# A change to a kernel

A Trainium2 kernel in raw Bass. Each change is traced through the code before it is run; then its result is given, and at the end why.

## The inputs

From the reference program:

~~~python
D_MODEL = 2048
BATCH = 1
SEQ = 512
DEPTH = 1
DEC_BATCH = 8
DEC_SEQ = 16
PAST_LEN = 128
CHUNK = 64
N_PREV_CHUNKS = 8
BAND_PAST = N_PREV_CHUNKS * CHUNK
BAND = BAND_PAST + CHUNK
C_CONV = D_MODEL // 2
C_ATTN = D_MODEL - C_CONV
HEAD_DIM = 64
N_HEADS = C_ATTN // HEAD_DIM
CONV_WIDTH = 31
REL_CLIP = 256
N_KEYS = 128
N_EXPERTS = N_KEYS * N_KEYS
PEER_HEADS = 8
PEER_TOPK = 16
D_KEY = 256
D_HALF = D_KEY // 2
PEER_BLOCK = 128
N_IN = 2 * C_CONV + 3 * C_ATTN
EPS = 1e-6
kernel_name = 'hybrid_conv_bandattn_peer_stream_step'
_drawn_inputs = setup_inputs
def setup_inputs(seed: int = 0) -> dict:
    key = jax.random.key(seed)
    ks = jax.random.split(key, 24)
    f32 = jnp.float32
    def nrm(k, shape, s):
        return s * jax.random.normal(k, shape, f32)
    cache_len = min(BAND_PAST, PAST_LEN)
    return {
        'x_prompt': nrm(ks[0], (BATCH, SEQ, D_MODEL), 1.0),
        'x_sample': nrm(ks[1], (DEC_BATCH, DEC_SEQ, D_MODEL), 1.0),
        'c_prompt': nrm(ks[2], (BATCH, D_MODEL), 1.0),
        'c_sample': nrm(ks[3], (DEC_BATCH, D_MODEL), 1.0),
        'cache_conv': nrm(ks[4], (DEPTH, DEC_BATCH, CONV_WIDTH - 1, C_CONV), 0.5),
        'cache_attn_k': nrm(ks[5], (DEPTH, DEC_BATCH, cache_len, N_HEADS, HEAD_DIM), 1.0),
        'cache_attn_v': nrm(ks[6], (DEPTH, DEC_BATCH, cache_len, N_HEADS, HEAD_DIM), 1.0),
        'norm1_g': 1.0 + nrm(ks[7], (DEPTH, D_MODEL), 0.05),
        'norm2_g': 1.0 + nrm(ks[8], (DEPTH, D_MODEL), 0.05),
        'w_ada': nrm(ks[9], (DEPTH, D_MODEL, 6 * D_MODEL), 0.5 * D_MODEL ** -0.5),
        'b_ada': nrm(ks[10], (DEPTH, 6 * D_MODEL), 0.02),
        'w_in': nrm(ks[11], (DEPTH, D_MODEL, N_IN), D_MODEL ** -0.5),
        'w_dw': nrm(ks[12], (DEPTH, CONV_WIDTH, C_CONV), CONV_WIDTH ** -0.5),
        'b_dw': nrm(ks[13], (DEPTH, C_CONV), 0.02),
        'conv_ln_g': 1.0 + nrm(ks[14], (DEPTH, C_CONV), 0.05),
        'conv_ln_b': nrm(ks[15], (DEPTH, C_CONV), 0.02),
        'rel_bias_table': nrm(ks[16], (DEPTH, N_HEADS, 2 * REL_CLIP + 1), 0.3),
        'w_out': nrm(ks[17], (DEPTH, D_MODEL, D_MODEL), D_MODEL ** -0.5),
        'w_pq': nrm(ks[18], (DEPTH, D_MODEL, PEER_HEADS * D_KEY), D_MODEL ** -0.5),
        'sub_keys': nrm(ks[19], (DEPTH, 2, N_KEYS, D_HALF), D_HALF ** -0.5),
        'u_experts': nrm(ks[20], (DEPTH, N_EXPERTS, D_MODEL), D_MODEL ** -0.5),
        'v_experts': nrm(ks[21], (DEPTH, N_EXPERTS, D_MODEL), 0.5),
        'final_g': 1.0 + nrm(ks[22], (D_MODEL,), 0.05),
    }
def setup_inputs(seed=0):
    import zlib
    import numpy as np
    out = dict(_drawn_inputs(seed))
    spreads = {}
    factors = {'norm2_g': 2.868,
     'b_dw': 6.945,
     'conv_ln_g': 5.151,
     'conv_ln_b': 8.0,
     'rel_bias_table': 4.572}
    for name, (base, spread) in spreads.items():
        noise = np.random.default_rng([zlib.crc32(name.encode()), seed]).standard_normal(out[name].shape)
        drawn = base * np.exp(spread * noise) if base else spread * noise
        out[name] = __import__('jax').numpy.asarray(drawn.astype(out[name].dtype))
    for name, factor in factors.items():
        out[name] = (out[name] * factor).astype(out[name].dtype)
    return out
~~~

## The kernel

This version passes the check below. Parts that the changes do not touch are left out, as marked.

~~~python
import concourse.bass as bass
from concourse import mybir
from contextlib import ExitStack
def hybrid_encoder_step(nc, ins, outs):
    F32 = mybir.dt.float32
    U32 = mybir.dt.uint32
    ALU = mybir.AluOpType
    ACT = mybir.ActivationFunctionType
    AX = mybir.AxisListType
    P = 128
    D = 2048
    KT = D // P
# ... lines 13 to 15 left out
    TP = 4
    T = TP + 1
# ... lines 18 to 30 left out
    NRING = 4
# ... lines 32 to 37 left out
    TX = 2
    TY = T - TX
    NX, NY = TX * P, TY * P
    NPY = NP - NX
    PW = 512
    PAIR = 2 * P
    ctx = ExitStack()
    with ctx:
        def sem(name):
            return ctx.enter_context(nc.semaphore(name))
        R0 = ctx.enter_context(nc.sbuf_tensor("R0", [P, NRING * KT * BW], F32))
        RB = ctx.enter_context(nc.sbuf_tensor("RB", [P, 32880], F32))
        MS = ctx.enter_context(nc.sbuf_tensor("MS", [P, 3776], F32))
        PB = [ctx.enter_context(nc.psum_tensor(f"bank{i}", [P, 512], F32)) for i in range(8)]
        def rb(a, n, p=P):
            return RB[0:p, a:a + n]
# ... lines 54 to 57 left out
        ring = R0[:, :].rearrange("p (s k n) -> p s k n", s=NRING, k=KT)
# ... lines 59 to 64 left out
        modT = misc(32 * 16).rearrange("p (k c) -> p k c", c=16)
        A1T = misc(16 * 16).rearrange("p (k c) -> p k c", c=16)
        prmT = misc(64)
# ... lines 68 to 75 left out
        part = sm[:, 24:44].rearrange("p (t c) -> p t c", c=4)
        ssq, rs, tmpa = sm[:, 0:5], sm[:, 8:13], sm[:, 16:21]
        nmax = sm[:, 44:50].rearrange("p (b n) -> p b n", b=2)
        esum = sm[:, 52:58].rearrange("p (b n) -> p b n", b=2)
# ... lines 80 to 86 stand in the diff
        junk1 = rb(18432, D)
        ccx = rb(18432, 2 * CC, 120).rearrange("p (h n) -> p h n", h=2)
        xt = [rb(KB + t * D, D) if t < TX else rb(UB + (t - TX) * D, D) for t in range(T)]
        ext = rb(24576, EXT, NH)
        hTX = rb(0, KT * NX).rearrange("p (k n) -> p k n", k=KT)
        hTY = rb(HY, KT * NY).rearrange("p (k n) -> p k n", k=KT)
        UPW, USW = CTX + NP, CTX + NS
        uP = rb(UB, CT * UPW).rearrange("p (c n) -> p c n", c=CT)
        uS = rb(UB + CT * UPW, CT * NB * USW).rearrange("p (c b n) -> p c b n", c=CT, b=NB)
        conv_out = rb(KB, CT * NT).rearrange("p (c n) -> p c n", c=CT)
        kT = rb(KB, CT * NT).rearrange("p (c n) -> p c n", c=CT)
        catX = rb(CX, KT * NX).rearrange("p (k n) -> p k n", k=KT)
        catY = rb(CY, KT * NY).rearrange("p (k n) -> p k n", k=KT)
# ... lines 100 to 107 left out
        ost = rb(29696, 2048).rearrange("p (b n) -> p b n", b=2)
# ... lines 109 to 117 left out
        vP = rb(HY + 4736, 2 * T * P).rearrange("p (b t n) -> p b t n", b=2, t=T)
        kC = rb(UB, 1024).rearrange("p (s n) -> p s n", s=NB)
        vC = rb(UB + 1024, 2048).rearrange("p (b s n) -> p b s n", b=2, s=NB)
        kCT = rb(UB + 3072, 2048).rearrange("p (b s n) -> p b s n", b=2, s=NB)
        qX = rb(UB + 5120, 1024).rearrange("p (s n) -> p s n", s=NB)
        qXd = bass.AP(tensor=qX.tensor, offset=qX.offset, ap=[list(qX.ap)[0], [P + NS, NB], [1, NS]])
# ... lines 124 to 129 stand in the diff
        n2Y = B2Y[0]
        h2TX = rb(UB, KT * NX).rearrange("p (k n) -> p k n", k=KT)
        h2TY = rb(CY, KT * NY).rearrange("p (k n) -> p k n", k=KT)
        q2s = VS.rearrange("p (b n) -> p b n", b=2)
# ... lines 134 to 162 left out
        turned = [late(3 * P).rearrange("p (o t) -> p o t", o=3) for i in range(2)]
# ... lines 164 to 196 left out
        s_small, s_x, s_cc, s_ext = sem("small_in"), sem("x_in"), sem("conv_cache_in"), sem("ext_saved")
        s_bada = sem("b_ada_in")
        s_const, s_pool = sem("consts"), sem("pool_chain")
        s_silu, s_setT, s_setE = sem("cond_silu"), sem("setup_transposed"), sem("setup_copied")
        mod_done, mod_free, mod_saved = sem("mod_done"), sem("mod_free"), sem("mod_saved")
        s_modT, s_A1 = sem("mod_transposed"), sem("A1_ready")
        s_sq, s_v1, s_r1, s_xn = sem("sumsq"), sem("var_ready"), sem("sqrt_ready"), sem("xn_ready")
        xT_done, xT_act, xT_dve = sem("xT_done"), sem("xT_copied_act"), sem("xT_copied_dve")
# ... lines 205 to 226 left out
        o_done, o_free = sem("wout_done"), sem("wout_free")
        s_h2, s_h2T, s_h2E = sem("h2_ready"), sem("h2_T"), sem("h2_copied")
        q_done, q_read, s_s, s_se = sem("q2_done"), sem("q2_read"), sem("key_scores"), sem("key_scores_read")
# ... lines 230 to 243 left out
        s_x1t = [sem(f"x1_saved_{t}") for t in range(T)]
# ... lines 245 to 253 left out
        class Chain:
            def __init__(self, eng, s):
                self.eng, self.s, self.n, self.base = eng, s, 0, 0
            def mark(self, ins):
                ins.then_inc(self.s, 1)
                self.n += 1
            def sync(self):
                self.eng.wait_ge(self.s, self.base + self.n)
            def link(self, ins):
                self.mark(ins)
                self.sync()
# ... lines 265 to 282 left out
        def _(sp):
            def load(name, j, col):
                sp.dma_start(ring[:, j], wv[name][:, :, bass.ds(col, BW)]).then_inc(w_in_s[j], 16)
# ... lines 286 to 308 left out
            def load_x_half(m, name, slot, at):
                half = m % 2
                sp.dma_start(wide[:, slot], wv[name][:, half * 8:half * 8 + 8, at:at + PW]).then_inc(w_in_s[slot], 16)
# ... lines 312 to 345 left out
            def load_pq(m):
                sp.dma_start(ring[:, m % 2], wv["w_pq"][:, :, m * BW:(m + 1) * BW]).then_inc(w_q[m % 2], 16)
            for m in range(NPH):
# ... lines 349 to 352 left out
                else:
                    sp.wait_ge(q_done, 2 * m - 2)
# ... lines 355 to 359 left out
            def block_used(b):
# ... lines 361 to 366 left out
                else:
                    sp.wait_ge(q_done, 16 + 4 * (b - 9))
            def load_quarter(n, name, at):
# ... lines 370 to 375 left out
                sp.dma_start(quad[:, q], wv[name][:, 4 * q:4 * q + 4, at:at + PW]).then_inc(w_in_s[q], 16)
# ... lines 377 to 379 left out
            def values_out(j):
                for t in range(TY):
# ... lines 382 to 384 left out
                    sp.dma_start(dst[:, j * PW:(j + 1) * PW], vstY[v]).then_inc(s_vsty[v % 2], 16)
            for n in range(24):
                if n in (0, 2):
                    sp.wait_ge(q_done, 14 + n)
# ... lines 389 to 391 left out
                if 19 <= n < 22:
                    i = n - 15
                    sp.wait_ge(s_oE, i - 1)
                    sp.dma_start(kvo["k", 0][i - 2] if i < 6 else kvo["k", 1], ost[:, i % 2]).then_inc(s_osty[i % 2], 16)
# ... lines 396 to 427 left out
            for t in range(TX, TP):
                sp.dma_start(x1[t], xp[t]).then_inc(s_x5, 16)
            sp.dma_start(x1[TP], xs).then_inc(s_x5, 16)
            spread(g1Y, 2, s_g1)
            spread(A2Y, 4, s_sc2)
            sp.dma_start(n2Y, rows(ins["norm2_g"].tensor, [[0, P]], D)).then_inc(s_n2, 16)
# ... lines 434 to 438 left out
            def x1_out(j, cols):
                for t in range(TX, T):
                    sp.wait_ge(o_free, 4 + 8 + 3 * j + t - TX + 1)
                    sp.dma_start(x1_d[t][:, cols], x1[t][:, cols]).then_inc(s_x1t[t], 16)
# ... lines 443 to 447 left out
            for t in range(TX, T):
                sp.wait_ge(s_h2, t + 1)
                sp.dma_start(h2_d[t], x1[t]).then_inc(s_h2s, 16)
            for b in range(11, 14):
                load_block(b, "w_pq", (b - 10) * PW)
            sp.wait_ge(q_done, 32)
# ... lines 454 to 462 left out
            def finals():
                sp.dma_start(g2b, rows(mod_d, [[0, P]], D, 5 * D)).then_inc(s_fin, 16)
                sp.dma_start(fgb, rows(ins["final_g"].tensor, [[0, P]], D)).then_inc(s_fin, 16)
# ... lines 466 to 497 left out
            sp.wait_ge(s_yst, 16 * T)
        @block.gpsimd
        def _(pool):
            ch = Chain(pool, s_pool)
            dma = pool.dma_start
            dma(cnd[0:1, :], ins["c_prompt"]).then_inc(s_small, 16)
            dma(cnd[1:NCND, :], ins["c_sample"]).then_inc(s_small, 16)
# ... lines 505 to 510 stand in the diff
            dma(mrow, rows(ins["b_ada"].tensor, [[0, NCND]], 2 * D)).then_inc(s_bada, 16)
            dma(mrow2, rows(ins["b_ada"].tensor, [[0, NCND]], 4 * D, 2 * D)).then_inc(s_bada, 16)
            ch.link(pool.memset(ident, 0.0))
            pool.affine_select(out=ident, in_=ident, compare_op=ALU.not_equal, fill=1.0, base=0,
# ... lines 515 to 517 left out
            ch.link(pool.memset(blockmask, 0.0))
            ch.link(pool.affine_select(out=bm, in_=bm, compare_op=ALU.is_ge, fill=FAR, base=0,
# ... lines 520 to 522 left out
            for t in range(TP):
                dma(xt[t], xp[t]).then_inc(s_x, 16)
            dma(xt[TP], xs).then_inc(s_x, 16)
            dma(outs["new_conv_sample"].rearrange("l b k c -> (l b) k c")[:, 0:CTX - NS, :],
                ins["cache_conv"].rearrange("l b k c -> (l b) k c")[:, NS:CTX, :]).then_inc(s_cso, 16)
            pool.wait_ge(s_sq, 5)
            ccv = ins["cache_conv"].rearrange("l (h b) k c -> (l h) (b k) c", h=2)
            for h in range(2):
                dma(ccx[:, h], ccv[h]).then_inc(s_cc, 16)
            pool.wait_ge(s_setE, 2)
            dma(ext_d[:, 0, :], ext).then_inc(s_ext, 16)
            pool.wait_ge(mod_free, 4 + NM)
            dma(mod_d[:, 2 * D:], mrow2).then_inc(mod_saved, 16)
            pool.wait_ge(s_ext, 16)
            dma(ext_d[:, 1:, :], ext_d[:, 0:1, :].to_broadcast([NH, P - 1, EXT])).then_inc(s_ext, 16)
            for v in range(2 * TX):
                j, t = divmod(v, TX)
                pool.wait_ge(z_free, 2 + 16 + v + 1)
                dma(kvo["v", 0][t][:, j * PW:(j + 1) * PW], vst[v]).then_inc(s_vst[v], 16)
            def rows_stored(i):
                if i < 2:
                    pool.wait_ge(s_oE, i + 1)
                if i == 0:
                    dma(outs["new_conv_prompt"].rearrange("l o k c -> (l o k) c"), ost[0:CTX, 0]).then_inc(s_ost[0], 16)
                elif i == 1:
                    for b in range(NB):
                        dma(outs["new_conv_sample"].rearrange("l b k c -> (l b) k c")[b, CTX - NS:, :],
                            ost[NS * b:NS * b + NS, 1]).then_inc(s_ost[1], 16)
                else:
                    dma(kvo["k", 0][i - 2], ost[:, i % 2]).then_inc(s_ost[i % 2], 16)
# ... lines 553 to 556 left out
            def first_values(hp):
# ... lines 558 to 560 left out
                dma(vPX[:, pb], kvo["v", 0].rearrange("t p n -> p t n")[:, 0:TX, cs]).then_inc(s_vx[pb], 16)
            for hp in range(NH // 2):
# ... lines 563 to 565 left out
                if hp == 1:
# ... lines 567 to 569 left out
                    dma(g1X, rows(mod_d, [[0, P]], D, 2 * D)).then_inc(s_g1x, 16)
                    dma(A2X, rows(mod_d, [[0, P]], D, 4 * D)).then_inc(s_sc2x, 16)
                    dma(B2X, rows(mod_d, [[0, P]], D, 3 * D)).then_inc(s_sh2x, 16)
                    dma(n2X, rows(ins["norm2_g"].tensor, [[0, P]], D)).then_inc(s_n2x, 16)
            pool.wait_ge(pv_done, NH)
            for t in range(TX):
                dma(x1[t], xp[t]).then_inc(s_x5x, 16)
# ... lines 577 to 583 left out
            for j, cols in ((2, slice(0, 3 * PW)), (3, slice(3 * PW, D))):
                for t in range(TX):
                    pool.wait_ge(o_free, 4 + 2 * j + t + 1)
                    dma(x1_d[t][:, cols], x1[t][:, cols]).then_inc(s_x1t[t], 16)
            pool.wait_ge(s_h2E, 4 * TX)
            pool.iota(iota_u, pattern=[[1, TOPK]], base=0, channel_multiplier=0).then_inc(s_iota, 1)
            def gather(dst, table, T_, c, signal):
                pool.sem_inc(pool_passed, 1)
                pool.indirect_dma_start(dst, None, table,
                                        bass.IndirectOffsetOnAxis(ap=expert[T_ % 2][:, c:c + 1], axis=0)).then_inc(signal, 16)
# ... lines 594 to 607 left out
            pool.wait_ge(s_h2, TX)
# ... lines 609 to 633 left out
            for i in range(2):
                pool.wait_ge(s_vsty[i], 16 * 3)
        @block.tensor
        def _(pe):
# ... lines 638 to 645 stand in the diff
            for h in range(2):
                t = tr(PB[6][:, h * P:(h + 1) * P], skn[:, h], P)
            t.then_inc(s_setT, 1)
            pe.wait_ge(s_silu, 1)
            for k in range(KT):
                t = tr(PB[7][:, 9 * k:9 * k + 9], cnd[:, k * P:(k + 1) * P], NCND)
            t.then_inc(s_setT, 1)
            pe.wait_ge(s_setE, 6)
            def modulate(n, b, slot):
                pe.wait_ge(mod_free, n + 1)
                for k in range(KT):
                    g = k % 4
                    m = pe.matmul(PB[4 + b][32 * g:32 * g + NCND, 0:BW], cT[:, k, :],
                                  ring[:, slot, k, :], start=(k < 4), stop=(k >= KT - 4))
                m.then_inc(mod_done, 1)
            def turn_mods(m):
# ... lines 662 to 664 left out
                t.then_inc(s_modT, 1)
            def turn_x(g0, g1):
                pe.wait_ge(s_xn, T)
                for g in range(g0, g1):
                    if g >= 3:
                        pe.wait_ge(xT_act, g - 2)
                    for i in range(4):
                        src = xt[i][:, g * P:(g + 1) * P] if g < KT else xt[TP][:, (4 * (g - KT) + i) * P:][:, 0:P]
                        t = tr(PB[g % 3][:, i * P:(i + 1) * P], src, P)
                    t.then_inc(xT_done, 1)
            def turn_conv_cache():
                pe.wait_ge(s_cc, 32)
                pe.wait_ge(xT_act, KT + 4)
                for c2 in range(4):
                    if c2 == 3:
                        pe.wait_ge(cc_E, 1)
                    for i in range(4):
                        c, h = 2 * c2 + i // 2, i % 2
                        t = tr(PB[c2 % 3][:, i * 120:(i + 1) * 120], ccx[:, h, c * P:(c + 1) * P], 120)
                    t.then_inc(cc_T, 1)
            for n in range(NM1):
                pe.wait_ge(w_in_s[n % 4], 16 * (n // 4 + 1))
                for i in range(2):
                    k = 2 * (n % 8) + i
                    for m in range(4):
                        mm = pe.matmul(PB[4 + n // 8][32 * m:32 * m + NCND, :], cT[:, k, :],
                                       tall[:, n % 4, i, m * PW:(m + 1) * PW], start=(k == 0), stop=(k == KT - 1))
                mm.then_inc(mod_done, 1)
                if 7 <= n < 12:
                    turn_x(4 * (n - 7), 4 * (n - 6))
                if n == 12:
                    turn_conv_cache()
                    for m in range(4, 8):
# ... lines 698 to 705 stand in the diff
                    w = weights[:, k]
                    for i, src in enumerate(srcs):
                        m = pe.matmul(PB[2 * par + i][:, 0:src.shape[-1]], w, src[:, k],
                                      start=(k == 0), stop=(k == KT - 1))
                m.then_inc(signal, 1)
            pe.wait_ge(cc_E, 4)
            def glu_and_modulation(i, first):
                for b in range(2):
                    pe.wait_ge(w_in_s[b], i * 16 + 16 * 5)
                    for c in range(2):
                        pe.wait_ge(z_free, i * 4 + (2 * b + c + 1))
                        project((hTX, hTY), ring[:, b, :, c * P:(c + 1) * P], c, z_done, first and b == c == 0)
# ... lines 718 to 746 left out
            def channel_sum(bank, src, wait, used):
                for c in range(CT):
# ... lines 749 to 751 left out
                    m = pe.matmul(PB[bank + 1][:, 0:P], mean_w, src(c)[:, NP:NT], start=(c == 0), stop=(c == CT - 1))
# ... lines 753 to 762 left out
            for m in range(2):
                for half in range(2):
                    first_rows(m, half)
            first_rows(2, 0)
# ... lines 767 to 776 stand in the diff
            first_rows(4, 1)
            pe.wait_ge(s_tE, 4)
            channel_sum(6, lambda c: ysq[:, c % 2], s_ysq, s_ysq_used)
            first_rows(5, 0)
            first_rows(5, 1)
            pe.wait_ge(s_lnv, 1)
            for u in range(4):
                j, t = divmod(u, TX)
                pe.wait_ge(z_free, 2 + 24 + u + 1)
                turn_rows(4 + u, ost[:, t, j * PW:(j + 1) * PW], 4 + u)
            def rows_out(i):
                if i >= 1:
                    pe.wait_ge(s_oE, i if i == 1 else i - 2)
                for c in range(CT):
                    src = (uL[:, c] if i == 0 else uC[:, c] if i == 1
# ... lines 792 to 806 left out
            def first_turn(h):
# ... lines 808 to 813 left out
                tr(PB[2 + b][:, 2 * P:3 * P], sPX[:, b, 1, 128:256], P).then_inc(pt_ready, 1)
# ... lines 815 to 834 left out
            def turn_h2(t, x):
                pe.wait_ge(s_h2, t + 1)
                for q in range(4):
                    for i in range(4):
                        k = 4 * q + i
                        m = tr(PB[4 * (t % 2) + q][:, i * P:(i + 1) * P], x[:, k * P:(k + 1) * P], P)
                    m.then_inc(s_h2T, 1)
# ... lines 842 to 850 left out
            def key_queries(G, src, tiles):
                for n in range(16):
                    m, c = divmod(n, 2)
                    if c == 0:
# ... lines 855 to 861 stand in the diff
                        if n == 1:
                            key_scores(G, 1, tiles)
                key_scores(G, 15, tiles)
            pe.wait_ge(s_cat, CT)
            pe.wait_ge(pv_read, NH)
            for j in range(4):
                for half in range(2):
                    weights_in(half)
                    for t in range(TX):
                        v = TX * j + t
                        if half == 0:
                            pe.wait_ge(o_free, v + 1)
                        m = half_rows(catX, half, half, t, v % 4)
                        if half:
                            m.then_inc(o_done, 1)
                        elif t == TX - 1:
                            m.then_inc(w_used, 1)
# ... lines 879 to 886 stand in the diff
            def quarter_columns(src, q, c, bank):
                for i in range(4):
                    m = pe.matmul(PB[bank][:, 0:NY], quad[:, q, i, c * P:(c + 1) * P], src[:, 4 * q + i],
                                  start=(q + i == 0), stop=(q + i == 6))
                return m
            def quarter_rows(src, q, t, bank):
                for i in range(4):
                    m = pe.matmul(PB[bank][:, :], src[:, 4 * q + i, t * P:(t + 1) * P], quad[:, q, i, :],
# ... lines 895 to 946 left out
            def turn_weights(h):
# ... lines 948 to 958 left out
                tr(PB[5][:, 0:P], sS[:, b, P:2 * P], P).then_inc(pt_ready, 1)
# ... lines 960 to 987 left out
            for j in range(4):
                for q in range(4):
                    weights_in(q)
                    for t in range(TY):
                        v = j * TY + t
                        if q == 0 and v >= 6:
                            pe.wait_ge(o_free, 4 + 8 + v - 5)
# ... lines 995 to 999 left out
            pe.wait_ge(o_free, 4 + 8 + 12)
            for t in range(TX, T):
                if t == TX + 1:
                    pe.wait_ge(s_sq, 2 * T)
                if t == TX + 2:
                    pe.wait_ge(s_h2E, 4 * (TX + 1))
                turn_h2(t, x1[t])
            pe.wait_ge(s_h2E, 4 * T)
            for b in range(4):
                for q in range(4):
                    weights_in(q)
                    for c in range(4):
# ... lines 1012 to 1015 left out
                        if q == 3:
                            m.then_inc(q_done, 1)
# ... lines 1018 to 1043 left out
            def dense(pair):
                pe.wait_ge(w_read, 64 * (pair + 1))
                for i in range(NKEY):
                    slot, landed = v_slot(pair, i)
                    pe.wait_ge(v_piece[slot], landed)
                    for h in range(2):
                        for q in range(4):
                            x = pe.matmul(PB[4 * h + q][:, :], W[:, i, h * P:(h + 1) * P],
                                          vring[slot][:, q * PW:(q + 1) * PW], start=(i == 0), stop=(i == NKEY - 1))
# ... lines 1053 to 1056 left out
                for t in (2 * pair, 2 * pair + 1):
                    turn_picks(t)
                for t in (2 * pair, 2 * pair + 1):
                    scatter_tokens(t)
                dense(pair)
# ... lines 1062 to 1068 stand in the diff
                if t >= 1:
                    act.wait_ge(s_sq, t)
                A(junk1, xt[t], ACT.Square, accum_out=ssq[:, t:t + 1]).then_inc(s_sq, 1)
            act.wait_ge(s_v1, 1)
            A(rs, tmpa, ACT.Sqrt).then_inc(s_r1, 1)
            act.wait_ge(s_setE, 6)
            for g in range(KT + 4):
                act.wait_ge(xT_done, g + 1)
                if g < KT:
                    A(hTX[:, g], PB[g % 3][:, 0:NX], ACT.Copy)
                    A(hTY[:, g, 0:NPY], PB[g % 3][:, NX:NP], ACT.Copy).then_inc(xT_act, 1)
                else:
                    A(hTY[:, 4 * (g - KT):4 * (g - KT) + 4, NPY:NY], PB[g % 3][:, :].rearrange("p (k n) -> p k n", k=4),
                      ACT.Copy).then_inc(xT_act, 1)
            act.wait_ge(s_A1, 1)
            act.wait_ge(xT_act, KT + 4)
            for k in range(KT):
                A(hTX[:, k], hTX[:, k], ACT.Identity, scale=A1T[:, k, 0:1], bias=modT[:, k, 0:1]).then_inc(xT_act, 1)
            act.sem_inc(z_free, 2)
            for n in range(16):
# ... lines 1089 to 1091 left out
                if kind == 0:
                    A(uP[:, c, CTX:CTX + NX], pa[:, 0:NX], ACT.Copy)
                    A(uP[:, c, CTX + NX:], pb[:, 0:NPY], ACT.Copy)
                    A(uS[:, c, :, CTX:], pb[:, NPY:NY].rearrange("p (b s) -> p b s", s=NS), ACT.Copy).then_inc(z_free, 1)
                else:
                    if c >= 2:
                        act.wait_ge(s_u, c - 1)
                    A(sig[:, c % 2, 0:NX], pa[:, 0:NX], ACT.Sigmoid)
                    A(sig[:, c % 2, NX:NT], pb[:, 0:NY], ACT.Sigmoid).then_inc(z_free, 1)
            def keep_columns(n, dst, scale=1.0):
                act.wait_ge(z_done, n + 1)
                A(dst, PB[n % 4][:, 0:dst.shape[-1]], ACT.Copy, scale=scale).then_inc(z_free, 1)
            def turned_rows(u, dst):
                t = u % 2
                act.wait_ge(s_tT, u + 1)
                A(dst[:, :, t * P:(t + 1) * P], PB[6 + t if u < 4 else u][:, :].rearrange("p (c n) -> p c n", c=4),
                  ACT.Copy).then_inc(s_tE, 1)
            act.wait_ge(s_u, 8)
            for v in range(4):
                keep_columns(16 + v, vst[v])
            act.wait_ge(mod_saved, 16)
# ... lines 1113 to 1118 stand in the diff
                        act.wait_ge(s_tT, t + 1)
                    keep_columns(20 + 2 * j + t, qst[:, t], -DH ** -0.5)
                for t in range(TX):
                    turned_rows(2 * j + t, catX[:, CT + 4 * j:CT + 4 * j + 4])
# ... lines 1123 to 1125 left out
            for c in range(CT):
                act.wait_ge(s_xc, c + 1)
                if c >= 2:
                    act.wait_ge(s_ysq_used, c - 1)
                A(ysq[:, c % 2], conv_out[:, c], ACT.Square).then_inc(s_ysq, 1)
            for t in range(TX):
# ... lines 1132 to 1144 stand in the diff
            def keep_rows(i):
                n = CTX if i == 0 else P
                act.wait_ge(s_oT, i + 1 if i < 2 else i - 1)
                if i < 2:
                    act.wait_ge(s_ost[i], 16)
                elif i == 6:
# ... lines 1151 to 1153 left out
                A(ost[0:n, i % 2, 0:512], PB[6][0:n, :], ACT.Copy)
                A(ost[0:n, i % 2, 512:1024], PB[7][0:n, :], ACT.Copy).then_inc(s_oE, 1)
            act.wait_ge(s_uc, 1)
            def first_exp(h):
# ... lines 1158 to 1160 left out
                A(sPX[:, b, 1], sPX[:, b, 1], ACT.Exp, scale=-1.0, bias=nmax[:, b, 1:2], accum_out=esum[:, b, 1:2]).then_inc(ex_ready, 1)
            def first_copy(h):
# ... lines 1163 to 1166 left out
                A(pTX[:, b], PB[2 + b][:, 0:384], ACT.Copy).then_inc(pt_read, 1)
            def first_out(h):
# ... lines 1169 to 1171 left out
                A(catX[r, CT + hp], PB[4 + b][r, 0:NX], ACT.Copy).then_inc(pv_read, 1)
# ... lines 1173 to 1181 left out
            def row_squares(t, x, ready):
                act.wait_ge(o_free, ready)
                for c in range(4):
                    if t >= 1:
                        act.wait_ge(s_sq, T + t)
                    m = A(PB[4 + c][:, :], x[:, c * 512:(c + 1) * 512], ACT.Square, accum_out=part[:, t, c:c + 1])
                m.then_inc(s_sq, 1)
                act.wait_ge(s_v1, t + 2)
                A(rs[:, t:t + 1], tmpa[:, t:t + 1], ACT.Sqrt).then_inc(s_r1, 1)
            def keep_h2T(t, dst, at):
                for q in range(4):
                    act.wait_ge(s_h2T, 4 * t + q + 1)
                    A(dst[:, 4 * q:4 * q + 4, at * P:(at + 1) * P],
                      PB[4 * (t % 2) + q][:, :].rearrange("p (k n) -> p k n", k=4), ACT.Copy).then_inc(s_h2E, 1)
            def keep_scores(G, n, dst, tiles):
                b = n % 2
                act.wait_ge(s_s, 16 * G + n + 1)
                A(dst[:, 0:tiles, n], PB[4 + 2 * b][:, 0:tiles * P].rearrange("p (t n) -> p t n", t=tiles), ACT.Copy).then_inc(s_se, 1)
            def keep_queries(G, dst, tiles):
                for n in range(16):
                    act.wait_ge(q_done, 16 * G + n + 1)
                    if n >= 2:
                        act.wait_ge(s_s, 16 * G + n - 1)
                    bank = PB[n % 4 if G else 2 * (n % 2)]
                    A(q2s[:, n % 2, 0:tiles * P], bank[:, 0:tiles * P], ACT.Copy).then_inc(q_read, 1)
# ... lines 1207 to 1216 stand in the diff
            for c in range(CT):
                keep_columns(36 + c, kT[:, c, NX:NT])
            for i in range(4, 7):
                keep_rows(i)
            for i in range(4):
                act.wait_ge(s_vst[i], 16)
            for v in range(2 * TY):
                act.wait_ge(z_done, 44 + v + 1)
                A(vstY[v], PB[v][:, :], ACT.Copy).then_inc(z_free, 1)
            def copy_pT(h):
                act.wait_ge(pt_ready, NH + h + 1)
                act.wait_ge(pv_done, NH + h)
                A(pT[:, 0:512], PB[3][:, :], ACT.Copy)
                A(pT[:, 512:1024], PB[4][:, :], ACT.Copy)
                A(pT[:, 1024:1152], PB[5][:, 0:P], ACT.Copy).then_inc(pt_read, 1)
            def head_out(h):
# ... lines 1233 to 1236 left out
                A(catY[r, CT + hp, NPY:NY], PB[7][r, 0:P], ACT.Copy).then_inc(pv_read, 1)
            def head_weights(h):
# ... lines 1239 to 1244 left out
                A(sS[:, b], sS[:, b], ACT.Copy, scale=esum[:, b, 2:3]).then_inc(p_ready, 1)
            for h in range(-1, NH + 2):
                if h % 2 == 1 and h + 1 < NH:
# ... lines 1248 to 1257 left out
                    A(kCT[:, hp % 2, 4:8, :], PB[4][:, :].rearrange("p (s n) -> p s n", s=4), ACT.Copy).then_inc(kct_E, 1)
                if 0 <= h < NH:
# ... lines 1260 to 1264 left out
                    A(sS[:, b], sS[:, b], ACT.Exp, scale=-1.0, bias=nmax[:, b, 2:3], accum_out=esum[:, b, 2:3]).then_inc(ex_ready, 1)
# ... lines 1266 to 1284 left out
            def copy_turned(t):
                act.wait_ge(tr_done, t + 1)
                A(turned[t % 2], PB[4 + t % 2][:, 0:3 * P].rearrange("p (o t) -> p o t", o=3), ACT.Copy).then_inc(tr_read, 1)
# ... lines 1288 to 1292 left out
            def second_rows(n):
                act.wait_ge(oh_abs, rows_made(n, ACT_ROWS))
                A(oneh[n % 4][:, 1], oneh[n % 4][:, 1], ACT.Relu, scale=-1.0, bias=ones).then_inc(oh_act, 1)
            def keep_W(t):
# ... lines 1297 to 1305 left out
                for n in range(n0, n1):
                    at = (t % 2) * P + 4 * (n - n0)
                    act.wait_ge(oh_used, n + 1)
                    A(W[:, :, at:at + 4], PB[n % 4][:, :].rearrange("p (t i) -> p i t", t=4), ACT.Copy).then_inc(w_read, 1)
# ... lines 1310 to 1319 left out
            def row_sqrt(n, at, w):
                act.wait_ge(f_v, n + 1)
                A(fin[:, at + 2 * w:at + 3 * w], fin[:, at + w:at + 2 * w], ACT.Sqrt).then_inc(f_r, 1)
            def last_squares(n, x, junk, at):
                act.wait_ge(f_x, n + 1)
                A(junk, x, ACT.Square, accum_out=fin[:, at:at + 1]).then_inc(s_sq, 1)
# ... lines 1326 to 1355 left out
        def _(dve):
            ch = Chain(dve, s_dve)
            V = nc.vector
            STT, TT, TS, CP = V.scalar_tensor_tensor, V.tensor_tensor, V.tensor_scalar, V.tensor_copy
            def refine(r, v, t):
                ch.link(TT(t, r, r, ALU.mult))
                ch.link(TT(t, t, v, ALU.mult))
                ch.link(TS(t, t, -0.5, 1.5, ALU.mult, ALU.add))
# ... lines 1364 to 1375 stand in the diff
            CP(cT, PB[7][:, 0:9 * KT].rearrange("p (k c) -> p k c", c=9)).then_inc(s_setE, 1)
            dve.wait_ge(s_setE, 6)
            dve.wait_ge(s_bada, 32)
            def modulated(n, m, b):
                dve.wait_ge(mod_done, n + 1)
                for g in range(4):
                    t = TT(m, PB[4 + b][32 * g:32 * g + NCND, 0:BW], m, ALU.add)
                    if g < 3:
                        ch.link(t)
                t.then_inc(mod_free, 1)
            def first_block(m):
                dve.wait_ge(mod_done, 16 if m < 4 else 8)
                row, g = mrow[:, m * PW:(m + 1) * PW], m % 4
                TT(row, PB[5 if m < 4 else 4][32 * g:32 * g + NCND, :], row, ALU.add).then_inc(mod_free, 2)
            dve.wait_ge(s_sq, T)
            ch.link(TS(tmpa, ssq, 1.0 / D, EPS, ALU.mult, ALU.add))
            dve.sem_inc(s_v1, 1)
            dve.wait_ge(s_r1, 1)
            ch.link(V.reciprocal(rs, rs))
            ch.link(refine(rs, tmpa, ssq))
            for t in range(T):
                TS(xt[t], xt[t], rs[:, t:t + 1], None, ALU.mult).then_inc(s_xn, 1)
# ... lines 1398 to 1406 left out
            dve.wait_ge(s_modT, 8)
            ch.link(CP(modT[:, :, 0:9], PB[3][:, :].rearrange("p (k c) -> p k c", c=16)[:, :, 0:9]))
            STT(out=A1T[:, :, 0:9], in0=modT[:, KT:, 0:9], scalar=1.0,
                in1=prmT[:, 0:KT].unsqueeze(2).to_broadcast([P, KT, 9]), op0=ALU.add, op1=ALU.mult).then_inc(s_A1, 1)
            dve.wait_ge(s_A1, 1)
            dve.wait_ge(xT_act, KT + 4)
            for k in range(KT):
# ... lines 1414 to 1417 left out
                TT(o, o, modT[:, k, 1:9].unsqueeze(2).to_broadcast([P, NB, NS]), ALU.add).then_inc(xT_dve, 1)
# ... lines 1419 to 1421 left out
            def gated(c):
                dve.wait_ge(z_free, 2 + c // 2 * 4 + 2 + c % 2 + 1)
                TT(uP[:, c, CTX:], uP[:, c, CTX:], sig[:, c % 2, 0:NP], ALU.mult)
                TT(uS[:, c, :, CTX:], uS[:, c, :, CTX:], sig[:, c % 2, NP:NT].rearrange("p (b s) -> p b s", s=NS),
                   ALU.mult).then_inc(s_u, 1)
            def conv(c):
# ... lines 1428 to 1434 left out
                for k in range(WID):
# ... lines 1436 to 1440 left out
                    else:
# ... lines 1442 to 1448 left out
                        ch.mark(STT(out=oS, in0=iS, scalar=w, in1=oS, op0=ALU.mult, op1=ALU.add))
# ... lines 1450 to 1457 left out
                    conv(2 * i - 1)
                two_blocks(8 * i + 6)
                gated(2 * i + 1)
            conv(6)
# ... lines 1462 to 1467 stand in the diff
                TT(conv_out[:, c, NP:NT], conv_out[:, c, NP:NT], PB[5][:, 0:P], ALU.subtract).then_inc(s_xc, 1)
            dve.wait_ge(s_ysq_used, CT)
            v, r = ysq[:, 0], ysq[:, 1]
            ch.mark(TS(v[:, 0:NP], PB[6][:, :], EPS, None, ALU.add))
            ch.link(TS(v[:, NP:NT], PB[7][:, 0:P], EPS, None, ALU.add))
            dve.sem_inc(s_lnv, 1)
            dve.wait_ge(s_lnr, 1)
            ch.link(V.reciprocal(r, r))
            ch.link(refine(r, v, lnt))
            for c in range(CT):
                TT(conv_out[:, c], conv_out[:, c], r, ALU.mult).then_inc(s_lnx, 1)
# ... lines 1479 to 1483 left out
            def first_max(h):
# ... lines 1485 to 1490 left out
                TTR(sPX[:, b, 1], PB[b][:, 0:256], biasPX[:, h % 4], 1.0, 3e38, ALU.add, ALU.min, nmax[:, b, 1:2]).then_inc(mx_ready, 1)
            def first_norm(h):
                b = h % 2
                dve.wait_ge(ex_ready, h + 1)
                ch.link(V.reciprocal(esum[:, b, 0:2], esum[:, b, 0:2]))
                TS(sPX[:, b, 0, 128:256], sPX[:, b, 0, 128:256], esum[:, b, 0:1], None, ALU.mult)
                TS(sPX[:, b, 1], sPX[:, b, 1], esum[:, b, 1:2], None, ALU.mult).then_inc(p_ready, 1)
# ... lines 1498 to 1502 left out
                    first_max(h + 1)
                first_norm(h)
            def residual(v, j, x, g):
                dve.wait_ge(o_done, v + 1)
# ... lines 1507 to 1514 stand in the diff
                ch.link(TS(v, q, 1.0 / D, EPS, ALU.mult, ALU.add))
                dve.sem_inc(s_v1, 1)
# ... lines 1517 to 1522 stand in the diff
            dve.wait_ge(s_x5x, 16 * TX)
            dve.wait_ge(s_g1x, 16)
            for i in range(4):
                dve.wait_ge(s_vst[i], 16)
            for v in range(4 * TX):
                j, t = divmod(v, TX)
                residual(v, j, x1[t], g1X)
                if v == 3:
                    dve.wait_ge(s_sc2x, 16)
# ... lines 1532 to 1540 stand in the diff
                dve.sem_inc(dve_passed, 1)
            def choose(g, k):
                t, h = divmod(g, NPH)
                at = slice(h * TOPK, (h + 1) * TOPK)
                here = t < TX or (t == TX and h < HEADS)
# ... lines 1546 to 1554 left out
                if k == 0:
# ... lines 1556 to 1559 left out
                    dve.sem_inc(dve_passed, 1)
# ... lines 1561 to 1574 left out
                elif k == 5:
                    if h == NPH - 1 and t >= 2:
                        dve.sem_inc(S_free, 1)
# ... lines 1578 to 1594 left out
                elif k == 12:
                    if h == NPH - 1:
                        dve.sem_inc(sub_rdy, 1)
# ... lines 1598 to 1611 left out
                else:
                    CP(expert[t % 2][:, at], tef).then_inc(idx_rdy, 1)
            def weigh_picks(t, k):
# ... lines 1615 to 1624 left out
                else:
                    dve.wait_ge(gel_rdy, t + 1)
                    TT(w, w, dots[t % 2], ALU.mult).then_inc(w_rdy, 1)
# ... lines 1628 to 1640 left out
            def row_scale(n, at, w):
                ch.link(TS(fin[:, at + w:at + 2 * w], fin[:, at:at + w], 1.0 / D, EPS, ALU.mult, ALU.add))
                dve.sem_inc(f_v, 1)
# ... lines 1644 to 1646 left out
            def row_out(x, at):
                STT(out=x, in0=x, scalar=fin[:, at:at + 1], in1=fgb, op0=ALU.mult, op1=ALU.mult).then_inc(s_y, 1)
            def drain():
                dve.wait_ge(vp_used, NKEY)
                for h in range(2):
                    for q in range(4):
                        CP(kept[h][:, q * PW:(q + 1) * PW], PB[4 * h + q][:, :]).then_inc(acc_read, 1)
# ... lines 1654 to 1668 left out
            def last_rows():
# ... lines 1670 to 1672 left out
                TT(x1r[2], x1r[2], acc, ALU.add).then_inc(f_x, 1)
                dve.wait_ge(vp_used, NKEY * 2)
                dve.wait_ge(s_x1l, 32)
                for h in range(2):
# ... lines 1677 to 1680 left out
                    TT(x1r[h], x1r[h], accd[h], ALU.add).then_inc(f_x, 1)
                dve.wait_ge(s_sq, 2 * T + 1)
                row_scale(1, 10, 1)
                row_out(x1r[2], 13)
                dve.wait_ge(s_sq, 2 * T + 3)
# ... lines 1686 to 1691 left out
            def step(n):
                g, s = divmod(n, TOPK)
                t, h = divmod(g, NPH)
                if n == TX * P:
                    dve.wait_ge(s_h2, TX + 1)
# ... lines 1697 to 1732 left out
            dve.wait_ge(s_h2E, 4 * TX)
# ... lines 1734 to 1762 left out
            def pair_queries(hp):
                CP(qXd, catY[:, CT + hp, NPY:NY].rearrange("p (b s) -> p b s", s=NS)).then_inc(s_qx, 1)
# ... lines 1765 to 1783 left out
            for v in range(4 * TY):
# ... lines 1785 to 1788 left out
                TT(x[:, at], x[:, at], wtmp[:, v % 2], ALU.add).then_inc(o_free, 1)
                if v == 1:
                    dve.wait_ge(s_sc2, 16 * (1 + NB))
                    dve.wait_ge(s_n2, 16)
                    for b in range(2):
                        STT(out=A2Y[b], in0=A2Y[b], scalar=1.0, in1=n2Y, op0=ALU.add, op1=ALU.mult).then_inc(s_A2, 1)
# ... lines 1795 to 1809 left out
            for p in range(NPH * TOPK):
                dve.wait_ge(pick_in[p % NPICK], 16 * (p // NPICK + 1 + (NG * TOPK // NU if p % NPICK < NU else 0)))
                if p == 0:
                    dve.wait_ge(w_rdy, T)
                else:
                    dve.wait_ge(v_used, p)
                STT(out=acc, in0=pick_rows[p % NPICK], scalar=weight[TP][:, p:p + 1], in1=acc,
                    op0=ALU.mult, op1=ALU.add).then_inc(v_used, 1)
# ... lines 1818 to 1827 left out
def kernel(**inputs):
# ... lines 1829 to 1833 left out
    arrays, ins, outs = {}, {}, {}
    for name in _INS:
        a = _np.ascontiguousarray(inputs[name])
        arrays[f"in_{name}"] = a
        ins[name] = nc.dram_tensor(f"in_{name}", a.shape, _mybir.dt.from_np(a.dtype), kind="ExternalInput").ap()
    for name, shape in _OUTS:
        outs[name] = nc.dram_tensor(f"out_{name}", shape, _mybir.dt.float32, kind="ExternalOutput").ap()
# ... lines 1841 to 1843 left out
~~~

## The check

Each version is built for the chip and then run in the instruction-level simulator with its race detector on. The run must end, and the outputs must be finite and agree with the reference within bounds. A version can fail by a data race, a semaphore race, a deadlock, NaN or inf, wrong values, a read of memory that it has not written, or a refusal by the build. The simulator fills memory that was never written with NaN and refuses most reads of bytes that still belong to an earlier tile. The race detector takes semaphore waits and drains, with what follows from them, as order. Queue order serves between TensorE's matmuls and transposes, except in the row-tile case below; on another engine it does not order a compute instruction's write after an earlier compute instruction's read, whatever the distance. It also counts as data races, when nothing orders them, two engines on one PSUM bank and 32-partition quadrant, reads included; two matmuls from different row tiles of one tiling mode into one bank and quadrant; and two Pool instructions in which different Q7 cores both read or both write the same 16 partitions, the cores being counted from each operand's start partition. A wait on an engine's compute instruction covers its earlier compute instructions. Most reads of SBUF or PSUM bytes last written under another tensor's name are refused, padding included.

## Change 1, to the kernel above

~~~diff
--- before.py
+++ after.py
@@ -80,7 +80,7 @@
         HY, CX, CY, KB, UB = 4096, 10240, 14336, 20480, 25600
         mrow = RB[32:32 + NCND, CX:CX + 2 * D]
         cnd = rb(4096, D, NCND)
-        prm = rb(6144, P, 40)
+        prm = rb(6144, P, 56)
         wdw = rb(6272, CC, WID)
         skn = rb(7296, 2 * P).rearrange("p (h n) -> p h n", h=2)
         mrow2 = rb(CX, 4 * D, NCND)
@@ -124,6 +124,10 @@
         x1 = [rb(t * D, D) if t < TX else rb(HY + (t - TX) * D, D) for t in range(T)]
         otmp = VS[:, 0:2 * PW].rearrange("p (b n) -> p b n", b=2)
         g1X, A2X, B2X, n2X = (R0[:, 8192 + i * D:8192 + (i + 1) * D] for i in range(4))
+        xnX = [n2X, g1X]
+        B2T = modT[:, 0]
+        sc2T = modT[:, 1]
+        A2T = modT[:, 2]
         g1Y = [rb(KB + i * D, D) for i in range(2)]
         A2Y = [rb(KB + (2 + i) * D, D) for i in range(2)]
         B2Y = [rb(KB + 4 * D, D), rb(KB, D)]
@@ -505,6 +509,7 @@
             dma(prm[0:16, :], ins["norm1_g"].rearrange("l (k p) -> (l k) p", p=P)).then_inc(s_small, 16)
             for i, n in enumerate(("b_dw", "conv_ln_g", "conv_ln_b")):
                 dma(prm[16 + 8 * i:24 + 8 * i, :], ins[n].rearrange("l (k p) -> (l k) p", p=P)).then_inc(s_small, 16)
+            dma(prm[40:56, :], ins["norm2_g"].rearrange("l (k p) -> (l k) p", p=P)).then_inc(s_small, 16)
             dma(wdw, ins["w_dw"].rearrange("l k c -> (l k) c")).then_inc(s_small, 16)
             dma(skn, ins["sub_keys"].rearrange("l h n d -> n (l h) d")).then_inc(s_small, 16)
             dma(ext[:, 255:EXT - 1], ins["rel_bias_table"].rearrange("l h n -> (l h) n")[:, 0:384]).then_inc(s_small, 16)
@@ -638,8 +643,8 @@
             def tr(out, in_, k):
                 return pe.transpose(out, in_, ident[0:k, 0:k])
             pe.wait_ge(s_const, 1)
-            pe.wait_ge(s_small, 16 * 9)
-            tr(PB[4][:, 0:40], prm, 40).then_inc(s_setT, 1)
+            pe.wait_ge(s_small, 16 * 10)
+            tr(PB[4][:, 0:56], prm, 56).then_inc(s_setT, 1)
             for c in range(CT):
                 t = tr(PB[5][:, 32 * c:32 * c + WID], wdw[:, c * P:(c + 1) * P], WID)
             t.then_inc(s_setT, 1)
@@ -698,8 +703,11 @@
                         turn_mods(m)
             for m in range(4):
                 turn_mods(m)
-            def project(srcs, weights, par, signal, scaled=False):
+            def project(srcs, weights, par, signal, scaled=False, turned=False):
                 for k in range(KT):
+                    if turned and k % 2 == 0:
+                        pe.wait_ge(s_h2E, k // 2 + 1)
+                        pe.wait_ge(xT_dve, KT + k // 2 + 1)
                     if scaled:
                         pe.wait_ge(xT_act, KT + 4 + k + 1)
                         pe.wait_ge(xT_dve, k + 1)
@@ -767,10 +775,14 @@
             first_rows(2, 1)
             first_rows(3, 0)
             pe.wait_ge(mod_free, 4 + NM)
+            for k in range(2 * KT):
+                t = tr(PB[4][:, k:k + 1], mrow2[0:1, D + k * P:D + (k + 1) * P], 1)
+            t.then_inc(s_modT, 1)
             turn_queries(0)
             first_rows(3, 1)
             pe.wait_ge(s_const, 2)
             pe.wait_ge(s_conv, 1)
+            pe.wait_ge(s_A1, 2)
             channel_sum(4, lambda c: conv_out[:, c], None, None).then_inc(s_mean, 1)
             first_rows(4, 0)
             turn_queries(1)
@@ -855,7 +867,7 @@
                         pe.wait_ge(w_q[m % 2], 16 * (4 * G + m // 2 + 1))
                     if n >= 2:
                         pe.wait_ge(q_read, 16 * G + n - 1)
-                    project((src,), ring[:, m % 2, :, c * P:(c + 1) * P], n % 2, q_done)
+                    project((src,), ring[:, m % 2, :, c * P:(c + 1) * P], n % 2, q_done, turned=(n == 0))
                     if n >= 1:
                         if n != 2:
                             key_scores(G, n - 1, tiles)
@@ -879,8 +891,11 @@
             pe.wait_ge(o_free, 4 + 8)
             pe.wait_ge(s_sq, T + TX)
             for t in range(TX):
-                turn_h2(t, x1[t])
-            pe.wait_ge(s_h2E, 4 * TX)
+                pe.wait_ge(s_xn, T + t + 1)
+                for k in range(KT):
+                    m = tr(PB[k // 2][:, (k % 2) * NX + t * P:(k % 2) * NX + (t + 1) * P], xnX[t][:, k * P:(k + 1) * P], P)
+                    if t == TX - 1 and k % 2:
+                        m.then_inc(s_h2T, 1)
             key_queries(0, h2TX, TX)
             pe.wait_ge(q_read, 16)
             pe.wait_ge(s_se, 16)
@@ -1062,7 +1077,7 @@
         @block.scalar
         def _(act):
             A = nc.scalar.activation
-            act.wait_ge(s_small, 16 * 9)
+            act.wait_ge(s_small, 16 * 10)
             A(cnd, cnd, ACT.Silu).then_inc(s_silu, 1)
             act.wait_ge(s_x, 16 * T)
             for t in range(T):
@@ -1113,6 +1128,8 @@
             for c in range(CT):
                 A(uC[:, c].rearrange("p (b s) -> p b s", s=NS), uS[:, c, :, CTX:], ACT.Copy)
             A(uL, uP[:, :, NP:NP + CTX], ACT.Copy).then_inc(s_uc, 1)
+            act.wait_ge(s_modT, 9)
+            A(modT[:, 0:2], PB[4][:, 0:2 * KT].rearrange("p (o k) -> p o k", o=2), ACT.Copy).then_inc(s_A1, 1)
             for j in range(2):
                 for t in range(TX):
                     if j:
@@ -1132,13 +1149,13 @@
                 keep_columns(24 + t, ost[:, t, 0:PW])
             act.wait_ge(s_lnv, 1)
             A(ysq[:, 1], ysq[:, 0], ACT.Sqrt).then_inc(s_lnr, 1)
-            for t in range(TX):
-                keep_columns(26 + t, ost[:, t, PW:2 * PW])
             for c in range(CT):
                 act.wait_ge(s_lnx, c + 1)
                 for dst, part_ in ((catX[:, c], conv_out[:, c, 0:NX]), (catY[:, c], conv_out[:, c, NX:NT])):
                     m = A(dst, part_, ACT.Silu, scale=prmT[:, 24 + c:25 + c], bias=prmT[:, 32 + c:33 + c])
                 m.then_inc(s_cat, 1)
+            for t in range(TX):
+                keep_columns(26 + t, ost[:, t, PW:2 * PW])
             act.wait_ge(s_cat, CT)
             for u in range(4):
                 turned_rows(4 + u, kT[:, 4 * (u // 2):4 * (u // 2) + 4])
@@ -1207,10 +1224,19 @@
                     if n >= 1:
                         keep_scores(G, n - 1, dst, tiles)
                 keep_scores(G, 15, dst, tiles)
+            for c in range(4):
+                for t in range(TX):
+                    act.wait_ge(o_free, 4 + 2 * c + t + 1)
+                    m = A(rb(UB + (2 * c + t) * PW, PW), x1[t][:, c * PW:(c + 1) * PW], ACT.Square, accum_out=part[:, t, c:c + 1])
+                    if c == 3:
+                        m.then_inc(s_sq, 1)
             for t in range(TX):
-                row_squares(t, x1[t], 4 + 6 + t + 1)
-            for t in range(TX):
-                keep_h2T(t, h2TX, t)
+                act.wait_ge(s_v1, t + 2)
+                A(rs[:, t:t + 1], tmpa[:, t:t + 1], ACT.Sqrt).then_inc(s_r1, 1)
+            act.wait_ge(s_A1, 3)
+            for k in range(0, KT, 2):
+                act.wait_ge(s_h2T, k // 2 + 1)
+                A(h2TX[:, k], PB[k // 2][:, 0:NX], ACT.Identity, scale=A2T[:, k:k + 1], bias=B2T[:, k:k + 1]).then_inc(s_h2E, 1)
             keep_queries(0, SX, TX)
             for c in range(CT):
                 keep_columns(28 + c, catY[:, CT + c], -DH ** -0.5)
@@ -1364,12 +1390,12 @@
                 return TT(r, r, t, ALU.mult)
             dve.sem_inc(mod_free, 4)
             dve.sem_inc(o_free, 4)
-            dve.wait_ge(s_small, 16 * 9)
+            dve.wait_ge(s_small, 16 * 10)
             ch.link(TS(ext[:, 255:EXT - 1], ext[:, 255:EXT - 1], -1.0, None, ALU.mult))
             CP(ext[:, 0:255], ext[:, 255:256].to_broadcast([NH, 255])).then_inc(s_setE, 1)
             V.memset(ext[:, EXT - 1:EXT], 0.0).then_inc(s_setE, 1)
             dve.wait_ge(s_setT, 3)
-            CP(prmT[:, 0:40], PB[4][:, 0:40]).then_inc(s_setE, 1)
+            CP(prmT[:, 0:56], PB[4][:, 0:56]).then_inc(s_setE, 1)
             CP(wdT[:, :, 0:WID], PB[5][:, 0:256].rearrange("p (c k) -> p c k", k=32)[:, :, 0:WID]).then_inc(s_setE, 1)
             CP(skT, PB[6][:, 0:256].rearrange("p (h n) -> p h n", h=2)).then_inc(s_setE, 1)
             dve.wait_ge(s_setT, 4)
@@ -1462,6 +1488,8 @@
             conv(7)
             ch.sync()
             dve.sem_inc(s_conv, 1)
+            dve.wait_ge(s_A1, 2)
+            STT(out=A2T, in0=sc2T, scalar=1.0, in1=prmT[:, 40:56], op0=ALU.add, op1=ALU.mult).then_inc(s_A1, 1)
             dve.wait_ge(s_mean, 1)
             for c in range(CT):
                 TT(conv_out[:, c, 0:NP], conv_out[:, c, 0:NP], PB[4][:, :], ALU.subtract)
@@ -1507,8 +1535,7 @@
                 at = slice(j * PW, (j + 1) * PW)
                 ch.link(TT(otmp[:, v % 2], PB[v % 4][:, :], g[:, at], ALU.mult))
                 TT(x[:, at], x[:, at], otmp[:, v % 2], ALU.add).then_inc(o_free, 1)
-            def norm_tile(t, scale, shift):
-                x = x1[t]
+            def row_scales(t):
                 r, v, q = rs[:, t:t + 1], tmpa[:, t:t + 1], ssq[:, t:t + 1]
                 dve.wait_ge(s_sq, T + t + 1)
                 ch.link(V.tensor_reduce(q, part[:, t], AX.X, ALU.add))
@@ -1517,6 +1544,9 @@
                 dve.wait_ge(s_r1, t + 2)
                 ch.link(V.reciprocal(r, r))
                 ch.link(refine(r, v, q))
+            def norm_tile(t, scale, shift):
+                x, r = x1[t], rs[:, t:t + 1]
+                row_scales(t)
                 dve.wait_ge(s_x1t[t], 32)
                 ch.link(STT(out=x, in0=x, scalar=r, in1=scale, op0=ALU.mult, op1=ALU.mult))
                 TT(x, x, shift, ALU.add).then_inc(s_h2, 1)
@@ -1532,9 +1562,20 @@
                     dve.wait_ge(s_n2x, 16)
                     STT(out=A2X, in0=A2X, scalar=1.0, in1=n2X, op0=ALU.add, op1=ALU.mult).then_inc(s_A2, 1)
             dve.wait_ge(s_A2, 1)
+            for t in range(TX):
+                row_scales(t)
+                ch.mark(TS(xnX[t], x1[t], rs[:, t:t + 1], None, ALU.mult))
+                ch.sync()
+                dve.sem_inc(s_xn, 1)
+            dve.wait_ge(s_A1, 3)
+            for k in range(1, KT, 2):
+                dve.wait_ge(s_h2T, k // 2 + 1)
+                TS(h2TX[:, k], PB[k // 2][:, NX:2 * NX], A2T[:, k:k + 1], B2T[:, k:k + 1], ALU.mult, ALU.add).then_inc(xT_dve, 1)
             dve.wait_ge(s_sh2x, 16)
             for t in range(TX):
-                norm_tile(t, A2X, B2X)
+                dve.wait_ge(s_x1t[t], 32)
+                ch.link(TT(x1[t], xnX[t], A2X, ALU.mult))
+                TT(x1[t], x1[t], B2X, ALU.add).then_inc(s_h2, 1)
             A16 = [P, TOPK, TOPK]
             def settle():
                 ch.sync()
~~~

### Trace

1. Hunks, in order.
- `prm` grows to 56 partitions of columns 6144..6271.
- New names: `xnX` over `n2X`, `g1X`; `B2T`, `sc2T`, `A2T` over `modT[:, 0..2]`.
- Pool gains a load of `norm2_g` into `prm[40:56]`, `s_small` +16.
- PE waits 160 and transposes 56 rows into PB[4].
- `project` gains `turned` waits on `s_h2E`, `xT_dve`.
- PE gains 32 one-row transposes of `mrow2` into PB[4], `s_modT` +1, and a wait `s_A1` 2.
- `key_queries` passes `turned=(n == 0)`.
- `turn_h2` for the first two tiles becomes transposes of `xnX` into all eight banks, `s_h2T` +8.
- ACT: `s_small` 160; copy of PB[4] to `modT[:, 0:2]`, `s_A1` +1; `keep_columns(26 + t)` after the Silu loop; squares into SBUF at UB; scaled copies of even k to `h2TX`, `s_h2E` +8.
- DVE: 56-column copy; `A2T`, `s_A1` +1; `row_scales` split off; `xnX`, `s_xn` +2; odd k of `h2TX`, `xT_dve` +8; `h2` from `xnX`.

2. Setup. `s_small` loads were two for `cnd`, one norm1, three for the loop, then `wdw`, `skn`, `ext`: 9. The new one makes 10, matching all three waits of 160. `prm` ends at column 6272, where `wdw` starts, and `cnd` ends at 6144. `prmT = misc(64)` holds 56 columns. The identity used is `ident[0:56,0:56]`. Closed.

3. Do the 32 transposes take the right columns? `mrow2` holds modulation columns from 2D on, so `D + k*P` for k=0 is 3D (the shift, as `B2X` loads) and for k=16 is 4D (the scale, as `A2X` loads). Row 0 is `c_prompt`. The ACT copy views 32 columns as (o k), so `modT[:, 0]` is shift and `modT[:, 1]` scale, each 16 wide. The outputs are fp32, so the pairing of narrow transposes does not arise. `mod_free` at `4 + NM` makes the row final.

4. Can something destroy those bytes or PB[4]? `catX` and `catY` lie over `mrow2`. ACT waits `s_modT` 9 before its first `turned_rows` into `catX`. `turn_mods` runs for m=4..7 and 0..3, giving 8, so 9 is the new one. PB[4] is next written by `channel_sum(4...)`, behind `pe.wait_ge(s_A1, 2)`, which is the ACT read. Old `modT` readers: ACT's own bias reads, and DVE's reads, `modT[:, k, 1:9]` among them, which precede `s_u` 8, which ACT waits for. Closed.

5. Is there a cycle on `s_A1`? ACT reaches the wait for `s_modT` 9 after keeping blocks 16 to 19. PE reaches the transposes after `first_rows(3, 0)`, which needs banks freed by blocks no later than 19 (four banks, n % 4). The Pool's `mod_saved` needs `mod_free`, ext work and ACT's first five squares (`s_sq` 5), which come earlier. DVE waits for 2 after `conv(7)`, and ACT's increment does not need the convolution. The increments are ordered: DVE 1, ACT 2, DVE 3. `A2T` = (scale+1)*`prmT[:, 40:56]`, correct.

6. Moved `keep_columns(26 + t)`. PE waits `z_free` 2+24+u+1 for u=2, 3, so it now waits until the Silu loop ends. Silu needs `s_lnx`, which comes from DVE after `s_lnr`; ACT gives that earlier. DVE needs `s_ysq_used` CT, which PE signals before `first_rows(5, 0)`. No cycle. Newly concurrent with Silu's writes of `catX`/`catY` are the `first_rows(5, ...)` matmuls; the left-out body of `first_rows` should read `hTX` in columns 0..4095, but those lines are not printed.

7. Squares. For c=0, t=0 the wait is `o_free` 5, the first residual; for c=3, t=1 it is 12, the eighth. The junk covers UB..UB+4095, which is `h2TX`. DVE's writes there come after `s_h2T`, and PE signals it only after `pe.wait_ge(s_sq, T + TX)`. `s_sq` 6 comes with t=0, c=3, which has the three earlier parts of tile 0 before it. Closed.

8. `xnX`. `xnX[0]` overwrites `n2X`, read by the `A2X` instruction, closed by `dve.wait_ge(s_A2, 1)`. `xnX[1]` overwrites `g1X`, whose last reader is linked by `ch.link` in `residual`. `s_xn` had T=5; PE waits 6 and 7. DVE marks and syncs before `sem_inc`, so the data has landed.

9. Bank layout of the new transposes. `PB[k // 2][:, (k % 2) * NX + t * P : ...]` with NX=256: k=0 takes PB[0] columns 0..255 over both tiles, k=1 takes PB[0] columns 256..511. At t=1 the increment follows k=1, 3, ..., 15, so `s_h2T` = 1 means bank 0 is complete, and 8 means bank 7. PE's writes of later banks do not meet reads of an earlier one.

10. Who reads bank 0, and is there an order between them? ACT, k=0: `act.wait_ge(s_h2T, 1)` then `A(h2TX[:, k], PB[k // 2][:, 0:NX], ...)`, which is PB[0], all 128 partitions. DVE, k=1: `dve.wait_ge(s_h2T, k // 2 + 1)`, also 1, then `TS(h2TX[:, k], PB[k // 2][:, NX:2 * NX], ...)`, also PB[0], all partitions. The columns differ, but the Trainium skill on PSUM says that ScalarE and VectorE reads of one bank and quadrant collide even at disjoint columns, and the check counts reads.

11. Could another wait separate the pair? ACT waits `s_A1` 3, met long before by DVE; DVE waits the same value. ACT's increment goes to `s_h2E`, for which DVE waits only after this section (`4 * TX`). DVE's increment goes to `xT_dve`, which ACT does not wait for in its loop. PE's `turned` waits collect both but pass nothing back to either. Middle trip: ACT k=8 and DVE k=9 both wait 5 and read PB[4]. Last: k=14 and k=15 both wait 8 and read PB[7]. All eight pairs lack order. The suspicion stands.

12. The rest. `project` at k=0 waits `s_h2E` 1 and `xT_dve` 17 before PE rewrites PB[0], so both readers of bank 0 are done. Later k pairs collect all eight; the next output bank PB[2] is safe. `xT_dve` had 16 from the earlier loop. Before DVE posts `s_h2` it has waited `s_h2T` 8, so PE has finished with `xnX`. `x1` is rewritten only after `s_x1t[t]` 32. The arithmetic `x*r*A2+B2` is kept on both routes.

13. Weighing. No cycle, refusal or wrong index was found in the printed lines. The one fault is the pair of unordered ACT and DVE reads in every bank 0..7, missing order on any schedule, with both engines released by the same semaphore value. The forecast is a data race reported as a PSUM bank conflict, first on PB[0].

Verdict before the run: it fails with a data race (chance of passing: 4 in 100).

### Result

The version failed with a data race.

~~~text
PsumBankConflict: PSUM bank conflict (core 0): Activation READ(bank0) and the earlier DVE READ(bank0) both use PSUM bank 0, partitions 0-31, and nothing orders them: the earlier instruction is DVE instruction #915 and engine Activation is only synchronized with DVE instructions through #914.
Prior Instruction I-15782 : DVE TensorScalarPtr wait:S[h2_T]>=1 out=[dt.float32@RB_set+25856:[[32880, 128], [1, 256]]] in=[dt.float32@bank0_set+256:[[512, 128], [1, 256]], dt.float32@MS_set+545:[[3776, 128], [1, 1]], dt.float32@MS_set+513:[[3776, 128], [1, 1]]] op0=AluOpType.mult reverse0=False op1=AluOpType.add reverse1=False apply_transpose=False is_tensor_scalar_addr=False is_scalar_tensor_tensor=False is_tensor_tensor_scan=False negate_second_output=False  update:S[xT_copied_dve]++1
Current Instruction I-12865 : ACT Activation wait:S[h2_T]>=1 out=[dt.float32@RB_set+25600:[[32880, 128], [1, 256]]] in=[dt.float32@bank0_set:[[512, 128], [1, 256]], dt.float32@MS_set+512:[[3776, 128], [1, 1]], dt.float32@MS_set+544:[[3776, 128], [1, 1]], 0] func=ActivationFunctionType.Identity  update:S[h2_copied]++1
~~~

## Trying a fix

Steps 10 and 11 found it: DVE #915 (columns 256 on) and the Activation, synchronized only through #914, read bank 0 on `s_h2T` 1. All eight pairs need order; DVE waiting for `s_h2E` supplies it and lets ACT move to the next bank.

~~~diff
--- before.py
+++ after.py
@@ -1571,4 +1571,5 @@
             for k in range(1, KT, 2):
                 dve.wait_ge(s_h2T, k // 2 + 1)
+                dve.wait_ge(s_h2E, k // 2 + 1)
                 TS(h2TX[:, k], PB[k // 2][:, NX:2 * NX], A2T[:, k:k + 1], B2T[:, k:k + 1], ALU.mult, ALU.add).then_inc(xT_dve, 1)
             dve.wait_ge(s_sh2x, 16)
~~~

Each DVE read of bank `k // 2` now follows the ACT read of that bank, and ACT never returns to it. ACT's loop waits for nothing from the odd-k loop, so no cycle arises; no count changes. The remaining risk is that `q_done` and `s_h2E` no longer imply that `x1`, `A2X` and `B2X` are finished with, and left-out users of that storage may have relied on it. A pass is somewhat more likely than not. Chance of passing: 66 in 100.

The patched version passed the check.

The run confirms that the DVE wait for `s_h2E` orders both reads of each bank, and that the left-out users of `x1`, `A2X` and `B2X` feared in the forecast do not break the check; the patched version was not run on a chip. The try says that ACT never returns to a bank, which holds only within this loop: `keep_queries` later reads `PB[0]` and `PB[2]` on ACT. Those reads follow `q_done`, which PE posts only after its `turned` waits have collected all eight new `xT_dve` increments, so they are ordered after the DVE reads. The patch cures the fault with an order that this layout requires. It gives up reading both halves of one bank at once; the even and odd split stays.

## Why change 1 failed

The rule is on the Trainium skill's PSUM page and in the check: two engines on one PSUM bank and quadrant need an order, even for two reads of different columns. Before the change `keep_h2T` gave these banks to ACT alone, so no DVE read could meet its own.

A chip would be harmed where the reads overlap, and nothing in the failing version prevents overlap: the PSUM page reports `PSUM_COLLISION`, completion with error 1004, and mostly wrong data for colliding ScalarE and VectorE reads, disjoint columns included.

The trace in hindsight. The forecast before the first run was right. Step 10 decided it, and step 11 excluded any other wait between the two reads. Step 5 says too broadly that ACT's increment does not need the convolution: ACT first waits for `s_u` 8, and DVE posts the eighth in `gated(7)`, likely after `conv(5)`, since the loop's header is left out. It does not need `conv(6)` or `conv(7)`, so there is still no cycle.

The counts hold on recount: `s_small` 160, `s_modT` 9, `o_free` 5 and 12, `s_sq` 6 for tile 0, `xT_dve` 17 at k=0, and `PB[4]` with wait 5 at k=8. Step 6 rested on the left-out body of `first_rows`, as it says, and step 5's bank argument rests on the same body without saying so. The patched version keeps the code examined in steps 2 to 8, and its pass settles those doubts for the checker, not for a chip. The conflicts on banks 1 to 7 were not run to a report.

To carry over. When a PSUM evacuation is divided between ScalarE and VectorE, list for each bank and quadrant which engine reads it, and require that waits order the two engines there, directly or through another engine, even if both only read different columns.
